# A change to a kernel

A Trainium2 kernel in raw Bass. Each change is traced through the code before it is run; then its result is given, and at the end why.

## The inputs

From the reference program:

~~~python
D_MODEL = 1024
BATCH = 1
SEQ = 256
DEPTH = 1
CHUNK = 64
PLE_DIM = 256
HEAD_DIM = 64
SWA_HEADS = 8
SWA_KV_HEADS = 2
SWA_GROUP = SWA_HEADS // SWA_KV_HEADS
WINDOW = 128
SWA_BLOCK = WINDOW
FOX_HEADS = 8
FOX_BLOCK = 128
D_FF = 4 * D_MODEL
N_BRANCH = 2
RMS_EPS = 1e-6
SWA_Q = SWA_HEADS * HEAD_DIM
SWA_KV = SWA_KV_HEADS * HEAD_DIM
FOX_W = FOX_HEADS * HEAD_DIM
GATE_W = N_BRANCH * D_MODEL
SPLIT_POINTS = tuple(np.cumsum([SWA_Q, SWA_KV, SWA_KV, FOX_W, FOX_W, FOX_W, FOX_HEADS]).tolist())
D_IN = SPLIT_POINTS[-1] + GATE_W
N_HEADS_A = 8
HEAD_DIM_A = 64
ROT_DIM = HEAD_DIM_A // 4
ROPE_THETA = 500000.0
N_HEADS_IDX = 8
HEAD_DIM_IDX = 64
TOPK_MAX = 256
Q_BLOCK = 128
N_HEADS_R = 4
HEAD_DIM_RK = 128
HEAD_DIM_RV = 256
RET_CHUNK = 128
RET_THETA = 10000.0
D_FF_2 = 2816
NORM_EPS = 1e-6
NEG = -1e30
D_IN_2 = sum(SPLIT_SIZES)
_drawn_inputs = setup_inputs
def setup_inputs(seed=0):
    out = dict(first_inputs(seed))
    for name, value in second_inputs(seed + 1).items():
        if name != "x":
            out[name + "_2"] = value
    return out
def setup_inputs(seed=0):
    import zlib
    import numpy as np
    out = dict(_drawn_inputs(seed))
    spreads = {}
    factors = {'g_mix': 6.805,
     'swa_sinks': 8.0,
     'g_mlp': 3.138,
     'g_ple': 132.809,
     'g_final': 2.716,
     'b_ada_2': 4.975,
     'norm1_w_2': 8.0,
     'gn_w_2': 8.0,
     'norm2_w_2': 8.0,
     'final_norm_w_2': 24.104}
    for name, (base, spread) in spreads.items():
        noise = np.random.default_rng([zlib.crc32(name.encode()), seed]).standard_normal(out[name].shape)
        drawn = base * np.exp(spread * noise) if base else spread * noise
        out[name] = __import__('jax').numpy.asarray(drawn.astype(out[name].dtype))
    for name, factor in factors.items():
        out[name] = (out[name] * factor).astype(out[name].dtype)
    return out
~~~

## The kernel

This version passes the check below. Parts that the changes do not touch are left out, as marked.

~~~python
from contextlib import ExitStack
import numpy as np
import concourse.bass as bass
from concourse import mybir
P = 128
F32 = mybir.dt.float32
F32R = mybir.dt.float32r
BF16 = mybir.dt.bfloat16
ALU = mybir.AluOpType
ACT = mybir.ActivationFunctionType
AX = mybir.AxisListType
SEQ = 256
TILES = SEQ // P
D = 1024
KT = D // P
HD = 64
HEADS = 8
EPS = 1e-6
BIG = 1e30
LO_ROW = 64
# ... lines 21 to 28 left out
KEYS = P + SEQ
# ... lines 30 to 39 left out
C_SWA = 128
C_CAUSAL = C_SWA + KEYS
C_UPPER = C_CAUSAL + KEYS
C_COS_A = C_UPPER + P
# ... lines 44 to 50 stand in the diff
    c[:, C_IDENT:C_IDENT + P] = np.eye(P)
    for t, (k0, k1) in enumerate(TILE_KEYS):
        k = np.arange(k1 - k0)[None, :]
        a = q + t * P
# ... lines 55 to 60 stand in the diff
        ang = np.arange(SEQ, dtype=np.float32)[:, None] * inv[None, :]
        h = dim // 2
# ... lines 63 to 74 left out
SIGNALS = {
# ... lines 76 to 79 left out
    "ada_rows_in": "the modulation's rows, 128 columns a partition", "stored": "parts of the output written",
    "hi_done": "ACT: units' upper halves", "lo_done": "DVE: units' lower halves, the raw slot is free",
# ... lines 82 to 88 stand in the diff
    "half_done": "DVE: rstd / 2", "nr8_done": "DVE: -rstd / 8", "h_done": "DVE: quarters of the residual",
    "hg_done": "DVE: quarters of residual * g_final", "y_ready": "DVE: the blocks' outputs (2, then 4)",
    "evac": "ACT: chunks out of their banks", "roped": "DVE: chunks rotated", "natT_bank": "PE: banks of transposed q, k",
# ... lines 92 to 116 left out
    def add(self, loads, slot=None):
# ... lines 118 to 129 left out
def build(nc, x, p, g_mix, w_in, b_forget, swa_sinks, w_br_swa, w_br_fox, w_mix_out, g_mlp, w_ff1, w_ff2,
# ... lines 131 to 160 left out
        for kk in range(4):
            st.add([(0, 512, wide(ff2, 4 * (j - 1) + kk))])
    U_FFE = len(st.slot)
    for kk in range(4):
        st.add([(0, 512, wide(ff2, 4 * (FF_CHUNKS - 1) + kk))])
    U_PP = len(st.slot)
    for kk in range(2):
# ... lines 168 to 207 left out
    with ExitStack() as ctx:
        def sb(name, shape, dt=F32):
            return ctx.enter_context(nc.sbuf_tensor(name, shape, dt))
        sems = {name: ctx.enter_context(nc.semaphore(name)) for name in SIGNALS}
        def sem(name):
            return sems[name]
# ... lines 214 to 219 left out
        sT_lo = sb("sT_lo", [P, KT, SEQ], F32R)
        h = sb("h", [P, TILES, D])
        nat = sb("nat", [P, 2, TILES, 512])
# ... lines 223 to 245 stand in the diff
            at[0] += n
            assert at[0] <= 768
# ... lines 248 to 252 left out
        neg_half = sm(8).rearrange("p (k t) -> p k t", t=2)
        half_rstd = sm(4).rearrange("p (k t) -> p k t", t=2)
        sink = sm(8)
        nsink = sm(8)
        bf = sm(8)
        rmin = sm(48).rearrange("p (n t) -> p n t", t=2)
# ... lines 259 to 277 left out
        def z(c0, *dims):
            n = int(np.prod(dims))
            assert c0 + n <= Z.shape[1]
            v = Z[:, c0:c0 + n]
            if len(dims) == 2:
# ... lines 283 to 298 stand in the diff
        pg = z(8 * D, TILES, D)
        g_row = z(12800, D)
        pp0 = z(6 * D, 512)
        ada_rows = z(6 * D + 512, 512)[0:8, :]
# ... lines 303 to 325 stand in the diff
        block = ctx.enter_context(nc.Block())
        def spans(u):
            return max(d + n for d, n, _ in st.loads[u])
        @block.sync
        def _(sp):
# ... lines 331 to 336 left out
            sp.dma_start(cst[:, C_IDENT:C_IDENT + P], consts[:, C_IDENT:C_IDENT + P]).then_inc(sem("ident_in"), 16)
# ... lines 338 to 342 left out
            sp.dma_start(cst[:, P:], consts[:, P:]).then_inc(sem("consts_in"), 16)
# ... lines 344 to 374 left out
            for t in range(TILES):
                for half in range(2):
                    sp.wait_ge(sem("y_ready"), TILES + 2 * t + half + 1)
# ... lines 378 to 381 left out
        def _(pool):
            pool.dma_start(vrows[0:8, :], g_mix[0].rearrange("(k p) -> k p", p=P)).then_inc(sem("g_mix_in"), 16)
            pool.dma_start(sink, swa_sinks.partition_broadcast(P).rearrange("p a n -> p (a n)")).then_inc(sem("sinks_in"), 16)
            pool.dma_start(bf, b_forget.partition_broadcast(P).rearrange("p a n -> p (a n)")).then_inc(sem("forget_in"), 16)
            roots = [0]
            def root(k, n=1, t0=0, t1=TILES):
                roots[0] += 1
# ... lines 389 to 402 stand in the diff
            root(1)
            with pool.Fori(1, KT) as kt:
# ... lines 405 to 409 left out
            for i, v in enumerate((2, 5)):
                part = ada_acc[0:1, v * D:(v + 1) * D]
                nc.gpsimd.tensor_tensor(part, part, gate_b[0:1, i, :], ALU.add).then_inc(sem("gate_bias_added"), 1)
            root(2)
# ... lines 414 to 419 stand in the diff
                pool.wait_ge(sem("gvar"), i + 1)
                nc.gpsimd.tensor_tensor(grstd[:, i, :], gvar[:, i, :], neg_half[:, 0, :], ALU.pow).then_inc(sem("grstd"), 1)
            pool.wait_ge(sem("mixed_done"), 8)
            pool.dma_start(grow2, final_norm_w_2[None, :].partition_broadcast(P).rearrange("p a n -> p (a n)")).then_inc(sem("grow2_in"), 16)
# ... lines 424 to 427 left out
        def _(act):
            done = [0]
            def split_hi(u, n, landed_at, used_at):
# ... lines 431 to 433 left out
                nc.scalar.activation(w_hi[:, u % SPLIT, :, 0:n], raw[:, st.slot[u], :, 0:n], ACT.Copy).then_inc(hi_done, 1)
# ... lines 435 to 455 left out
            def squares(k, half, ready, count, src=None, tiles=range(TILES)):
                src = h if src is None else src
                for t in tiles:
# ... lines 459 to 462 left out
                    nc.scalar.activation(junk[:, :], src[:, t, 512 * half:512 * half + 512], ACT.Square, scale=D ** -0.5,
                                         accum_out=sq[:, k, half, t:t + 1]).then_inc(sem("squares"), 1)
# ... lines 465 to 474 stand in the diff
                last.then_inc(sem("exp_done"), 1)
            def head_pt(n):
                act.wait_ge(sem("pt_done"), n + 1)
                if n >= 2:
                    act.wait_ge(sem("pv_done"), n - 1)
                nc.scalar.activation(probT[:, n % 2, :], B[:, 6, 0:KEYS], ACT.Copy).then_inc(sem("pt_copied"), 1)
            def head_out_hi(m, kt):
                act.wait_ge(sem("pv_done"), 2 * m + 2)
                nc.scalar.activation(sT_hi[:, kt, :], B[:, 7, (m % 2) * SEQ:(m % 2 + 1) * SEQ], ACT.Copy).then_inc(sem("aT_hi"), 1)
            def to_nat(k, t, src, scale, dst=None):
                return nc.scalar.activation(nat[:, k % 2, t, 0:512] if dst is None else dst, src, ACT.Copy, scale=scale)
            act.wait_ge(sem("vec_T"), 1)
            nc.scalar.activation(vec[:, 0:8], B[:, 7, 0:8], ACT.Copy).then_inc(sem("vec_done"), 1)
# ... lines 488 to 497 left out
            nc.scalar.activation(vec[:, 8:], B[:, 7, 8:V_ROWS], ACT.Copy).then_inc(sem("vec_done"), 1)
            act.wait_ge(units_used, 4)
            for t in range(TILES):
                r = rstd[:, 0, t:t + 1]
# ... lines 502 to 508 stand in the diff
                split_to(4 * c + 3 + AHEAD)
                act.wait_ge(units_used, 4 * c + 4)
                if 2 <= c < 4:
                    act.wait_ge(sem("natT_bank"), 2 * c - 3)
                for t in range(TILES):
# ... lines 514 to 520 stand in the diff
                if c == 1:
                    act.wait_ge(sem("f_logit"), 1)
                    nc.scalar.activation(fa, fz, ACT.Abs).then_inc(sem("f_act"), 1)
                    act.wait_ge(sem("f_act"), 1)
                    nc.scalar.activation(fa, fa, ACT.Exp, scale=-1.0).then_inc(sem("f_act"), 1)
                    act.wait_ge(sem("f_act"), 2)
# ... lines 527 to 534 stand in the diff
                if n < 16 and n % 4 == 3:
                    c = 5 + n // 4
# ... lines 537 to 555 left out
            nc.scalar.activation(ctmp, vec[:, V_C:V_C + 8], ACT.Tanh, scale=0.5).then_inc(sem("c_tanh"), 1)
# ... lines 557 to 561 left out
            def relu2(j_done):
                for t in range(TILES):
                    nc.scalar.activation(nat[:, 0, t, :], B[:, t, :], ACT.Relu, scale=rstd[:, 1, t:t + 1]).then_inc(sem("relu"), 1)
# ... lines 565 to 610 left out
            def ple_gate(half):
                if half == 0:
                    act.wait_ge(units_used, U_PG + 4)
                for t in range(TILES):
# ... lines 615 to 618 left out
                    nc.scalar.activation(pg[:, t, 512 * half:512 * half + 512], B[:, 4 + 2 * half + t, :], ACT.Tanh,
                                         scale=half_rstd[:, 1, t:t + 1]).then_inc(sem("pg_exp"), 1)
# ... lines 621 to 642 left out
            def gate_rows(i):
                act.wait_ge(sem("gate_sum"), i + 1)
                nc.scalar.activation(gate_b[:, i // 2, 512 * (i % 2):512 * (i % 2) + 512], B[:, 4 + i, :], ACT.Copy,
                                     scale=0.5).then_inc(sem("gate_b"), 1)
# ... lines 647 to 655 left out
            act.wait_ge(sem("y_ready"), TILES)
            for q in range(60):
# ... lines 658 to 660 left out
                if q % 4 == 3:
                    act.wait_ge(units_used, u + 1)
                    if c in (2, 3, 5, 6):
                        act.wait_ge(sem("natT_bank"), {2: 9, 3: 10, 5: 12, 6: 14}[c])
                    for t in range(TILES):
                        bank = B[:, 2 * (c % 2) + t, :]
                        if c == 1:
                            for dup in range(2):
                                to_nat(1, t, bank[:, 0:HD], 1.0, nat[:, 1, t, dup * HD:(dup + 1) * HD])
                            last = to_nat(1, t, bank[:, HD:HD + 8], HEADS ** -0.5, iw[:, t, :])
# ... lines 671 to 677 stand in the diff
                            last = nc.scalar.activation(gr[:, t, 512 * (c - 9):512 * (c - 8)], bank, ACT.Tanh, scale=0.5)
                        else:
# ... lines 680 to 683 left out
                if 13 <= q < 21:
# ... lines 685 to 688 left out
                    nc.scalar.activation(prob[:, i % 2, :], B[:, 4 + i % 2, 0:KEYS], ACT.Relu).then_inc(sem("index_relu"), 1)
# ... lines 690 to 695 left out
                if q >= 47 and (q - 47) % 3 == 0 and (q - 47) // 3 < R_HEADS:
# ... lines 697 to 700 left out
                    for t in range(TILES):
                        last = nc.scalar.activation(nat[:, i % 2, t, 0:R_DV], B[:, 6 + i % 2, t * R_DV:(t + 1) * R_DV], ACT.Identity,
                                                    scale=grstd[:, i, t:t + 1], bias=gshift[:, i, t:t + 1])
# ... lines 704 to 722 left out
            def ffn_tanh(par):
                nc.scalar.activation(ffn_gate[:, par, :].rearrange("p (t n) -> p t n", t=2), B[:, 0:2, 0:256], ACT.Tanh,
                                     scale=0.5).then_inc(sem("ffn_tanh"), 1)
# ... lines 726 to 750 left out
        def _(dve):
            done = [0]
            chain = [0]
            def link(ins):
                chain[0] += 1
                ins.then_inc(sem("dve_chain"), 1)
                dve.wait_ge(sem("dve_chain"), chain[0])
            def split_to(u_last):
                for u in range(done[0], u_last + 1):
                    dve.wait_ge(hi_done, u + 1)
                    n = spans(u)
                    nc.vector.tensor_tensor(w_lo[:, u % SPLIT, :, 0:n], raw[:, st.slot[u], :, 0:n],
                                            w_hi[:, u % SPLIT, :, 0:n].bitcast(F32), ALU.subtract).then_inc(lo_done, 1)
# ... lines 764 to 782 left out
            def copy_T(k, dst, banks, n):
                for i, b in enumerate(banks):
                    dve.wait_ge(sem("natT_bank"), natb[0] + 1)
                    last = nc.vector.tensor_copy(dst[:, 2 * i:2 * i + n, :], B[:, b, 0:n * SEQ].rearrange("p (k n) -> p k n", k=n))
# ... lines 787 to 799 stand in the diff
                if swa:
                    link(nc.vector.tensor_tensor(psum_e[:, n, :], psum_e[:, n, :], esink[:, n, :], ALU.add))
                link(nc.vector.reciprocal(rden[:, n, :], psum_e[:, n, :]))
# ... lines 803 to 805 left out
            def head_out_lo(m, kt):
                dve.wait_ge(sem("aT_hi"), m + 1)
                nc.vector.tensor_tensor(sT_lo[:, kt, :], B[:, 7, (m % 2) * SEQ:(m % 2 + 1) * SEQ],
                                        sT_hi[:, kt, :].bitcast(F32), ALU.subtract).then_inc(sem("aT_lo"), 1)
            nc.vector.memset(zero_r[:, :].bitcast(F32), 0.0)
            nc.vector.memset(one_row[:, :].bitcast(F32), 0.0).then_inc(sem("zeros"), 1)
            dve.wait_ge(sem("zeros"), 1)
# ... lines 813 to 822 left out
            nc.vector.tensor_scalar(half_rstd[:, 0, :], rstd[:, 0, :], 0.5, None, ALU.mult).then_inc(sem("half_done"), 1)
# ... lines 824 to 835 stand in the diff
            last.then_inc(sem("tables"), 1)
            dve.wait_ge(sem("sinks_in"), 16)
            nc.vector.tensor_scalar(nsink, sink, -1.0, None, ALU.mult).then_inc(sem("nsink"), 1)
            dve.wait_ge(sem("nsink"), 1)
            dve.wait_ge(sem("forget_in"), 16)
            dve.wait_ge(sem("evac"), 1)
            for t in range(TILES):
# ... lines 843 to 865 stand in the diff
                    head_out_lo(n // 2 - 2, n // 2 - 2)
            def gate_branch(g, half, bank):
                for t in range(TILES):
                    v = gates[:, t, g, 512 * half:512 * half + 512]
                    nc.vector.scalar_tensor_tensor(v, v, 1.0, B[:, bank + t, :], ALU.add, ALU.mult).then_inc(sem("gated"), 1)
            def merge(half, count):
                for t in range(TILES):
                    dve.wait_ge(sem("gated"), count + t + 1)
                    nc.vector.tensor_tensor(nat[:, half, t, :], gates[:, t, 0, 512 * half:512 * half + 512],
                                            gates[:, t, 1, 512 * half:512 * half + 512], ALU.add).then_inc(sem("mixed_done"), 1)
            def add_h(t, half, bank, factor=1.0):
                v = h[:, t, 512 * half:512 * half + 512]
                nc.vector.scalar_tensor_tensor(v, B[:, bank, :], factor, v, ALU.mult, ALU.add).then_inc(sem("h_done"), 1)
# ... lines 879 to 956 left out
            dve.wait_ge(sem("g_row_in"), 16)
# ... lines 958 to 964 left out
            def add_ple(half, tiles):
                for t in tiles:
# ... lines 967 to 969 left out
                    hv = h[:, t, 512 * half:512 * half + 512]
# ... lines 971 to 1016 left out
            nc.vector.tensor_scalar(vec[:, V_GN:V_GN + 8], vec[:, V_GN:V_GN + 8], 0.5, None, ALU.mult).then_inc(sem("gn_half"), 1)
# ... lines 1018 to 1023 left out
            for t in range(TILES):
                nc.vector.tensor_scalar(h[:, t, :], pg[:, t, :], rstd[:, 3, t:t + 1], None, ALU.mult).then_inc(sem("y_ready"), 1)
# ... lines 1026 to 1039 left out
            def rope_full(k):
                v = nat[:, k % 2, :, :].rearrange("p t (h d) -> p t h d", d=R_DK)
                tab = [cst[:, c:c + P].rearrange("p (t d) -> p t d", t=2)[:, :, None, :].to_broadcast([P, 2, R_HEADS, 64]) for c in (C_COS_R, C_SIN_R)]
# ... lines 1043 to 1056 stand in the diff
                if q in (24, 28):
                    dve.wait_ge(sem("evac"), 9 + c)
# ... lines 1059 to 1070 left out
                if q in TOP_ROUNDS:
                    i = TOP_ROUNDS.index(q)
                    if i == 0:
                        dve.wait_ge(sem("index_sum"), HEADS)
# ... lines 1075 to 1078 left out
                    for t, (k0, k1) in enumerate(TILE_KEYS):
                        last = nc.vector.match_replace(work[:, k0:k1], top8[:, t, :], src[:, k0:k1], TAKEN)
                    link(last)
                if q == 31:
# ... lines 1083 to 1089 stand in the diff
                    head_out_lo((q - 37) // 2 + 8, (q - 37) // 2)
                if q in (40, 44):
                    dve.wait_ge(sem("evac"), 9 + c)
                    for t in range(TILES):
                        v = gr[:, t, 512 * (c - 10):512 * (c - 9)]
                        nc.vector.scalar_tensor_tensor(v, v, 1.0, B[:, 2 * ((c - 1) % 2) + t, :], ALU.add, ALU.mult).then_inc(sem("gr_done"), 1)
                if q >= 44 and (q - 44) % 3 == 0 and (q - 44) // 3 < R_HEADS:
# ... lines 1097 to 1101 left out
                    nc.vector.tensor_tensor(prob[:, i % 2, :], B[:, 4 + i % 2, 0:KEYS], decay[:, i, :], ALU.mult).then_inc(sem("decayed"), 1)
# ... lines 1103 to 1134 left out
            def add_gated(t, half, bank, g, i):
# ... lines 1136 to 1139 left out
                hv = h[:, t, 512 * half:512 * half + 512]
# ... lines 1141 to 1207 left out
            def final_norm(t):
                dve.wait_ge(sem("rstd_done"), 6 + t)
                for half in range(2):
                    hv = h[:, t, 512 * half:512 * half + 512]
                    nc.vector.scalar_tensor_tensor(hv, hv, rstd[:, 6, t:t + 1], grow2[:, 512 * half:512 * half + 512], ALU.mult,
                                                   ALU.mult).then_inc(sem("y_ready"), 1)
# ... lines 1214 to 1224 left out
        def _(pe):
# ... lines 1226 to 1229 left out
            def unit_pair(u, xh, xl, kt0, banks, first, last, n=None):
                n = spans(u) if n is None else n
                s = u % SPLIT
                for kk in range(2):
                    for t in range(TILES):
                        rows = slice(t * P, (t + 1) * P)
# ... lines 1236 to 1238 left out
            def last_unit(u, xh, xl, kt0, banks):
                s = u % SPLIT
                for t in range(TILES):
                    rows = slice(t * P, (t + 1) * P)
# ... lines 1243 to 1246 left out
            def unit_wide(u, xh, xl, kt, banks, first, last):
                s = u % SPLIT
                for t in range(TILES):
                    rows = slice(t * P, (t + 1) * P)
# ... lines 1251 to 1254 left out
            def transposes(banks, src, name, nk=2):
                for i, b in enumerate(banks):
                    for kk in range(nk):
# ... lines 1258 to 1265 stand in the diff
                    pe.wait_ge(sem("pt_copied"), n)
# ... lines 1267 to 1282 stand in the diff
            pe.wait_ge(sem("x_in0"), 32)
            transposes((0, 1), lambda t, k: h[:, t, k * P:(k + 1) * P], "wt_done")
            pe.wait_ge(sem("x_in1"), 32)
            transposes((2, 3), lambda t, k: h[:, t, (4 + k) * P:(5 + k) * P], "wt_done")
            for c in range(5):
                banks = (2 * (c % 2), 2 * (c % 2) + 1)
# ... lines 1289 to 1298 left out
                if c == 0:
                    pe.wait_ge(sem("vectors_in"), 112)
                    pe.wait_ge(sem("vec_done"), 1)
                    nc.tensor.transpose(B[:, 7, 0:V_ROWS], vrows[0:V_ROWS, :], ident[0:V_ROWS, 0:V_ROWS]).then_inc(sem("vec_T"), 1)
                if c >= 1:
                    k = c - 1
                    pe.wait_ge(sem("evac"), c)
                    if k:
                        pe.wait_ge(sem("natT_copied"), k)
# ... lines 1308 to 1311 left out
                if c == 2:
# ... lines 1313 to 1317 left out
                    nc.tensor.matmul(B[0:LO_ROW + HEADS, 7, P:SEQ], lf[:, 1, :], upper, start=False, stop=True).then_inc(sem("cum_done"), 1)
            for n in range(2 * HEADS + 4):
# ... lines 1320 to 1336 left out
                if n < 16:
                    if n == 0:
                        pe.wait_ge(sem("tables"), 1)
# ... lines 1340 to 1373 stand in the diff
                pe.wait_ge(lo_done, u + 1)
                unit_pair(u, sT_hi, sT_lo, 4 + 2 * (i % 2), ((4, 5), (6, 7))[i // 2], i % 2 == 0, i % 2 == 1)
# ... lines 1376 to 1461 left out
            for i in range(4):
                g, c0 = i // 2, 512 * (i % 2)
# ... lines 1464 to 1481 left out
            NAT_T = {7: (4, (6, 7), 2), 11: (5, (6,), 1), 15: (6, (6, 7), 2), 19: (7, (6, 7), 2), 27: (8, (6, 7), 2), 31: (9, (6, 7), 2)}
            for q in range(60):
# ... lines 1484 to 1493 left out
                if q in NAT_T:
                    k, banks, nk = NAT_T[q]
# ... lines 1496 to 1498 left out
                    pe.wait_ge(sem("natT_copied"), k)
                    transposes(banks, lambda t, kk: nat[:, k % 2, t, kk * P:(kk + 1) * P], "natT_bank", nk)
                if 13 <= q < 21:
                    i = q - 13
                    if i == 0:
# ... lines 1504 to 1534 stand in the diff
                    if i >= 2:
                        pe.wait_ge(sem("decayed"), i - 1)
# ... lines 1537 to 1539 left out
                if q >= 46 and (q - 46) % 3 == 0 and (q - 46) // 3 < R_HEADS:
# ... lines 1541 to 1551 left out
                    nc.tensor.matmul(o[:, R_DV:2 * R_DV], w[:, SEQ:KEYS], v1, start=False, stop=True).then_inc(sem("av_done"), 1)
# ... lines 1553 to 1616 left out
            for t in range(TILES):
                rows = slice(t * P, (t + 1) * P)
# ... lines 1619 to 1643 left out
~~~

## The check

Each version is built for the chip and then run in the instruction-level simulator with its race detector on. The run must end, and the outputs must be finite and agree with the reference within bounds. A version can fail by a data race, a semaphore race, a deadlock, NaN or inf, wrong values, a read of memory that it has not written, or a refusal by the build. The simulator fills memory that was never written with NaN and refuses most reads of bytes that still belong to an earlier tile.

## Change 1, to the kernel above

~~~diff
--- before.py
+++ after.py
@@ -44,7 +44,8 @@
 C_SIN_A = C_COS_A + 16
 C_COS_R = C_SIN_A + 16
 C_SIN_R = C_COS_R + P
-C_COLS = C_SIN_R + P
+C_SLOPE = C_SIN_R + P
+C_COLS = C_SLOPE + HEADS // 2
 def constants():
     q = np.arange(P)[:, None]
     c = np.zeros((P, C_COLS), np.float32)
@@ -55,6 +56,7 @@
         chunk = a // 64 - k // 64
         c[:, C_SWA + k0:C_SWA + k1] = np.where((chunk >= 0) & (chunk <= 2), np.abs(a - k), FAR)
         c[:, C_CAUSAL + k0:C_CAUSAL + k1] = np.where(k <= a, 0.0, BIG)
+    c[:, C_SLOPE:C_COLS] = 2.0 ** (2 * np.arange(HEADS // 2)[None, :] + 1 + q // HD)
     c[:, C_UPPER:C_UPPER + P] = q <= np.arange(P)[None, :]
     for dim, theta, c0, s0 in ((16, 500000.0, C_COS_A, C_SIN_A), (R_DK, 10000.0, C_COS_R, C_SIN_R)):
         inv = (np.float32(1.0) / (np.float32(theta) ** (np.arange(0, dim, 2, dtype=np.float32) / np.float32(dim)))).astype(np.float32)
@@ -82,7 +84,7 @@
     "units_used": "PE: units' products done, the split slot is free", "last_first_tile": "PE: first tile of rows of a stage's last unit",
     "vec_T": "PE: vectors as columns", "vec_done": "ACT: their copies", "ones": "DVE: ones", "zeros": "DVE: zeros under the one-row table",
     "lf_zero": "DVE: zeros under the forget logs", "tables": "DVE: float32r tables", "nsink": "DVE: minus the sinks",
-    "neg_half": "Pool: exponent -1/2", "dve_chain": "DVE: results that its next instruction reads",
+    "neg_half": "Pool: exponent -1/2", "pads_zero": "Pool: zeros beside the heads' keys and values", "dve_chain": "DVE: results that its next instruction reads",
     "wt_done": "PE: banks transposed", "wt_hi": "ACT: their upper halves", "wt_lo": "DVE: their lower halves, the bank is free",
     "affine": "DVE: modulated contraction tiles", "affine_lo": "DVE: lower halves of modulated pairs",
     "squares": "ACT: sums of squares", "ms_done": "DVE: mean squares", "rstd_done": "Pool: rstd", "rstd_id": "DVE: diag(rstd), a tile of rows each",
@@ -223,23 +225,21 @@
         junk = sb("junk", [P, 512], BF16)
         cst = sb("cst", [P, C_COLS])
         zero_r = sb("zero_r", [P, P], F32R)
-        identr = sb("identr", [P, P], F32R)
-        slope_id = sb("slope_id", [P, HEADS, P], F32R)
         rstd_id = sb("rstd_id", [P, TILES, P])
-        swa_dist = sb("swa_dist", [P, KEYS], F32R)
-        causal_r = sb("causal_r", [P, KEYS], F32R)
+        selected = sb("selected", [P, KEYS])
         one_row = sb("one_row", [P, 16], F32R)
         pick = sb("pick", [LO_ROW + HEADS, HEADS, P], F32R)
-        cum = sb("cum", [LO_ROW + HEADS, 2, SEQ], F32R)
+        cum = sb("cum", [LO_ROW + HEADS, SEQ], F32R)
         ones_r = sb("ones_r", [P, P], F32R)
         vrows = sb("vrows", [P, P])
         vec = sb("vec", [P, V_ROWS])
         small = sb("small", [P, 768])
         gate_b = sb("gate_b", [P, 2, D])
-        Z = sb("Z", [P, 15360])
+        Z = sb("Z", [P, 16768])
         ones = ones_r[:, :].bitcast(F32)
         ident = cst[:, C_IDENT:C_IDENT + P]
         causal = cst[:, C_CAUSAL:C_CAUSAL + KEYS]
+        distance = cst[:, C_SWA:C_SWA + KEYS]
         upper = cst[:, C_UPPER:C_UPPER + P]
         at = [0]
         def sm(n):
@@ -283,16 +283,17 @@
                 v = v.rearrange("p (a b) -> p a b", a=dims[0])
             if len(dims) == 3:
                 v = v.rearrange("p (a b c) -> p a b c", a=dims[0], b=dims[1])
+            assert len(dims) <= 3
             return v
         prob = z(0, 2, KEYS)
         probT = z(768, 2, KEYS)
         qaT = z(1536, 4, SEQ)
-        kaT = z(2560, 2, SEQ)
-        va = z(3072, TILES, P)
-        qbT = z(3328, 4, SEQ)
-        kbT = z(4352, 4, SEQ)
-        vb = z(5376, TILES, 512)
-        gates = z(6400, TILES, 2, D)
+        ka_pad = z(2560, 2, 2, SEQ)
+        va_pad = z(3584, TILES, 5 * HD)
+        qbT = z(4224, 4, SEQ)
+        kb_pad = z(5248, 4, 2, SEQ)
+        vb_pad = z(7296, TILES, 17 * HD)
+        gates = z(9472, TILES, 2, D)
         ada_acc = z(0, 6 * D)
         ada_raw = z(6 * D, 4, 1536)
         p_sb = z(6 * D + 6144, TILES, SEQ)
@@ -303,23 +304,24 @@
         ada_hi, ada_lo = (v[:, :, :].rearrange("p k n -> p (k n)") for v in (xT_hi, xT_lo))
         ADA_PARTS = [((0, 0, 2 * D),), ((0, 3 * D, 2 * D),), ((0, 2 * D, D), (D, 5 * D, D))]
         iqT = z(1536, 4, SEQ)
-        ikT = z(2560, 1, SEQ)
-        score = z(2816, KEYS)
-        work = z(3200, KEYS)
+        ik_pad = z(2560, 1, 2, SEQ)
+        score = z(3072, KEYS)
+        work = z(3456, KEYS)
         decay = z(1536, R_HEADS, KEYS)
-        qsT = z(3584, 4, SEQ)
-        ksT = z(4608, 4, SEQ)
-        vs = z(5632, TILES, 512)
-        qrT = z(6656, 4, SEQ)
-        krT = z(7680, 4, SEQ)
-        vr = z(8704, TILES, D)
-        gr = z(10752, TILES, D)
-        gates2 = {(0, 0): z(3584, TILES, 512), (0, 1): z(4608, TILES, 512), (1, 0): z(5632, TILES, 512), (1, 1): z(12800, TILES, 512)}
-        temp = z(13824, 3, 512)
+        qsT = z(3840, 4, SEQ)
+        ks_pad = z(4864, 4, 2, SEQ)
+        vs_pad = z(6912, TILES, 17 * HD)
+        qrT = z(9088, 4, SEQ)
+        krT = z(10112, 4, SEQ)
+        vr = z(11136, TILES, D)
+        gr = z(13184, TILES, D)
+        gates2 = {(0, 0): z(3840, TILES, 512), (0, 1): z(4864, TILES, 512), (1, 0): z(5888, TILES, 512), (1, 1): z(15232, TILES, 512)}
+        temp = z(15232, 3, 512)
         grow2 = z(10752, D)
         ffn_gate = z(0, 2, 2 * 256)
         ffn_hid = z(1024, 2, 2 * 256)
-        selected = swa_dist
+        def values(pad):
+            return pad[:, :, HD:].rearrange("p t (h d) -> p t h d", d=2 * HD)[:, :, :, 0:HD]
         B = ctx.enter_context(nc.psum_tensor("B", [P, 8, 512], F32))
         landed = [ctx.enter_context(nc.semaphore(f"landed{i}")) for i in range(RAW)]
         hi_done, lo_done, units_used = sem("hi_done"), sem("lo_done"), sem("units_used")
@@ -389,14 +391,20 @@
                 pool.wait_ge(sem("ms_done"), roots[0])
                 nc.gpsimd.tensor_tensor(rstd[:, k:k + n, t0:t1], ms[:, k:k + n, t0:t1], neg_half[:, :, t0:t1][:, 0:n], ALU.pow)\
                     .then_inc(sem("rstd_done"), 1)
+            def zero(pad):
+                nc.gpsimd.memset(pad, 0.0).then_inc(sem("pads_zero"), 1)
             nc.gpsimd.memset(neg_half, -0.5).then_inc(sem("neg_half"), 1)
+            zero(ka_pad[:, :, :, :])
+            zero(va_pad[:, :, :])
+            zero(kb_pad[:, :, :, :])
+            zero(vb_pad[:, :, :])
             pool.wait_ge(sem("neg_half"), 1)
             root(0)
-            pool.dma_start(g_row, g_final[None, :].partition_broadcast(P).rearrange("p a n -> p (a n)")).then_inc(sem("g_row_in"), 16)
             for i, v in enumerate((2, 5)):
                 pool.dma_start(gate_b[0:1, i, :], b_ada_2[None, v * D:(v + 1) * D]).then_inc(sem("gate_bias_in"), 16)
             pool.wait_ge(sem("mixed_done"), 4)
             pool.dma_start(p_sb, p[0, 0].rearrange("(t p) n -> p t n", p=P)).then_inc(sem("p_in"), 16)
+            pool.dma_start(g_row, g_final[None, :].partition_broadcast(P).rearrange("p a n -> p (a n)")).then_inc(sem("g_row_in"), 16)
             wa = w_ada_2.rearrange("(k p) n -> p k n", p=P)
             for q in range(4):
                 pool.dma_start(ada_raw[:, q, :], wa[:, 0, 1536 * q:1536 * (q + 1)]).then_inc(sem(f"ada_in{q}"), 16)
@@ -414,6 +422,10 @@
             pool.wait_ge(sem("ada_rows_out"), 1)
             pool.dma_start(vrows[0:32, :], ada_rows.rearrange("r (k n) -> r k n", n=P)).then_inc(sem("ada_rows_in"), 16)
             root(3, 2)
+            pool.wait_ge(sem("y_ready"), TILES)
+            zero(ik_pad[:, :, :, :])
+            zero(ks_pad[:, :, :, :])
+            zero(vs_pad[:, :, :])
             pool.wait_ge(sem("selected"), 1)
             pool.dma_start(decay.rearrange("p r n -> p (r n)"), decay_dram).then_inc(sem("decay_in"), 16)
             for i in range(R_HEADS):
@@ -465,10 +477,8 @@
                     squared_so_far[0] += 1
             def head_exp(n, swa):
                 act.wait_ge(sem("rmin_done"), n + 1)
-                if n >= 2:
-                    act.wait_ge(sem("pt_done"), n - 1)
                 for t, (k0, k1) in enumerate(TILE_KEYS):
-                    last = nc.scalar.activation(prob[:, n % 2, k0:k1], B[:, 4 + n % 2, k0:k1], ACT.Exp, scale=-1.0,
+                    last = nc.scalar.activation(prob[:, n % 2, k0:k1], prob[:, n % 2, k0:k1], ACT.Exp, scale=-1.0,
                                                 bias=rmin[:, n, t:t + 1], accum_out=psum_e[:, n, t:t + 1])
                 if swa:
                     last = nc.scalar.activation(esink[:, n, :], rmin[:, n, :], ACT.Exp, bias=sink[:, n:n + 1])
@@ -502,7 +512,9 @@
                 for dup in range(2):
                     to_nat(0, t, B[:, t, 0:P].rearrange("p (g d) -> p g d", g=2), r,
                            nat[:, 0, t, 0:2 * P].rearrange("p (g u d) -> p g u d", g=2, u=2)[:, :, dup, :])
-                to_nat(0, t, B[:, t, P:2 * P], r, va[:, t, :])
+                if t == 0:
+                    act.wait_ge(sem("pads_zero"), 2)
+                to_nat(0, t, B[:, t, P:2 * P].rearrange("p (h d) -> p h d", d=HD), r, values(va_pad)[:, t, :, :])
                 last = to_nat(0, t, B[:, t, 2 * P:2 * P + 8], r, fz[:, t, :])
             last.then_inc(sem("evac"), 1)
             for c in range(1, 5):
@@ -514,7 +526,8 @@
                     bank = B[:, 2 * (c % 2) + t, :]
                     r = rstd[:, 0, t:t + 1]
                     if c == 4:
-                        last = to_nat(c, t, bank, r, vb[:, t, :])
+                        act.wait_ge(sem("pads_zero"), 4)
+                        last = to_nat(c, t, bank.rearrange("p (h d) -> p h d", d=HD), r, values(vb_pad)[:, t, :, :])
                     else:
                         last = to_nat(c, t, bank, nr8[:, t:t + 1] if c < 3 else r)
                 last.then_inc(sem("evac"), 1)
@@ -527,8 +540,7 @@
                     nc.scalar.activation(fa, fa, ACT.Ln, bias=1.0).then_inc(sem("f_act"), 1)
                 if c == 3:
                     act.wait_ge(sem("cum_done"), 1)
-                    nc.scalar.activation(cum[:, 0, :], B[0:LO_ROW + HEADS, 7, 0:SEQ], ACT.Copy)
-                    nc.scalar.activation(cum[:, 1, :], B[0:LO_ROW + HEADS, 7, 0:SEQ], ACT.Copy, scale=-1.0).then_inc(sem("cum_hi"), 1)
+                    nc.scalar.activation(cum[:, :], B[0:LO_ROW + HEADS, 7, 0:SEQ], ACT.Copy).then_inc(sem("cum_hi"), 1)
             for n in range(2 * HEADS + 4):
                 u = 20 + n
                 split_to(u + AHEAD)
@@ -671,7 +683,8 @@
                         elif c in (0, 2, 3, 5, 6):
                             last = to_nat((0, 1, 0, 1, 0, 0, 1)[c], t, bank, {0: HD ** -0.5, 2: -HD ** -0.5}.get(c, 1.0))
                         elif c == 4:
-                            last = to_nat(0, t, bank, 1.0, vs[:, t, :])
+                            act.wait_ge(sem("pads_zero"), 7)
+                            last = to_nat(0, t, bank.rearrange("p (h d) -> p h d", d=HD), 1.0, values(vs_pad)[:, t, :, :])
                         elif c in (7, 8):
                             last = to_nat(0, t, bank, 1.0, vr[:, t, 512 * (c - 7):512 * (c - 6)])
                         elif c in (9, 10):
@@ -787,13 +800,29 @@
                     natb[0] += 1
                 last.then_inc(sem("natT_copied"), 1)
             natb = [0]
-            def head_min(n, swa):
+            def copy_T_scaled(k, dst, banks, factors):
+                for i, b in enumerate(banks):
+                    dve.wait_ge(sem("natT_bank"), natb[0] + 1)
+                    for kk in range(2):
+                        m = 2 * i + kk
+                        last = nc.vector.tensor_scalar(dst[:, m, :], B[:, b, kk * SEQ:(kk + 1) * SEQ], factors[:, m:m + 1], None, ALU.mult)
+                    natb[0] += 1
+                last.then_inc(sem("natT_copied"), 1)
+            def copy_T_halves(k, dst, banks, n, zeros):
+                dve.wait_ge(sem("pads_zero"), zeros)
+                for i, b in enumerate(banks):
+                    dve.wait_ge(sem("natT_bank"), natb[0] + 1)
+                    for e, rows in enumerate((slice(0, HD), slice(HD, P))):
+                        last = nc.vector.tensor_copy(dst[rows, 2 * i:2 * i + n, e, :], B[rows, b, 0:n * SEQ].rearrange("p (k n) -> p k n", k=n))
+                    natb[0] += 1
+                last.then_inc(sem("natT_copied"), 1)
+            def head_min(n, table, slope=1.0, floor=BIG):
                 dve.wait_ge(sem("scores_done"), n + 1)
+                if n >= 2:
+                    dve.wait_ge(sem("pt_done"), n - 1)
                 for t, (k0, k1) in enumerate(TILE_KEYS):
-                    last = nc.vector.tensor_reduce(rmin[:, n, t:t + 1], B[:, 4 + n % 2, k0:k1], AX.X, ALU.min)
-                if swa:
-                    link(last)
-                    last = nc.vector.tensor_scalar(rmin[:, n, :], rmin[:, n, :], nsink[:, n:n + 1], None, ALU.min)
+                    last = nc.vector.tensor_tensor_reduce(prob[:, n % 2, k0:k1], B[:, 4 + n % 2, k0:k1], table[:, k0:k1], slope, floor,
+                                                          ALU.add, ALU.min, rmin[:, n, t:t + 1])
                 last.then_inc(sem("rmin_done"), 1)
             def head_norm(n, swa):
                 dve.wait_ge(sem("exp_done"), n + 1)
@@ -824,12 +853,8 @@
             nc.vector.tensor_scalar(nr8, rstd[:, 0, :], -HD ** -0.5, None, ALU.mult).then_inc(sem("nr8_done"), 1)
             split_to(AHEAD + 2)
             dve.wait_ge(sem("consts_in"), 16)
-            nc.vector.tensor_copy(identr[:, :], ident)
-            nc.vector.tensor_copy(swa_dist[:, :], cst[:, C_SWA:C_SWA + KEYS])
-            nc.vector.tensor_copy(causal_r[:, :], causal)
             split_to(AHEAD + 3)
             for i in range(HEADS):
-                nc.vector.tensor_scalar(slope_id[:, i, :], ident, 2.0 ** -(i + 1), None, ALU.mult)
                 nc.vector.tensor_copy(pick[0:LO_ROW, i, :], cst[0:LO_ROW, C_IDENT + i:C_IDENT + i + 1].to_broadcast([LO_ROW, P]))
                 low = C_IDENT + LO_ROW + i
                 last = nc.vector.tensor_copy(pick[LO_ROW:LO_ROW + HEADS, i, :], cst[LO_ROW:LO_ROW + HEADS, low:low + 1].to_broadcast([HEADS, P]))
@@ -843,23 +868,29 @@
                 last = nc.vector.tensor_tensor(fz[:, t, :], fz[:, t, :], bf, ALU.add)
             last.then_inc(sem("f_logit"), 1)
             split_to(7 + AHEAD)
-            copy_T(0, kaT, (4,), 2)
+            copy_T_halves(0, ka_pad, (4,), 2, 1)
             dve.wait_ge(sem("f_act"), 3)
             dve.wait_ge(sem("lf_zero"), 1)
             for row in (0, LO_ROW):
                 nc.vector.scalar_tensor_tensor(lf[:, :, row:row + HEADS], fz, 0.0, fa, ALU.min, ALU.subtract).then_inc(sem("log_f"), 1)
-            for k, dst in ((1, qaT), (2, qbT), (3, kbT)):
+            for k in (1, 2, 3):
                 split_to(4 * k + 7 + AHEAD)
-                copy_T(k, dst, (4, 5), 2)
+                if k == 1:
+                    copy_T_scaled(1, qaT, (4, 5), cst[:, C_SLOPE:C_COLS])
+                elif k == 2:
+                    copy_T(2, qbT, (4, 5), 2)
+                else:
+                    copy_T_halves(3, kb_pad, (4, 5), 2, 3)
                 if k == 2:
                     dve.wait_ge(sem("cum_hi"), 1)
                     low = slice(LO_ROW, LO_ROW + HEADS)
-                    link(nc.vector.tensor_tensor(cum[low, 0, :], B[low, 7, 0:SEQ], cum[low, 0, :].bitcast(F32), ALU.subtract))
-                    nc.vector.tensor_scalar(cum[low, 1, :], cum[low, 0, :].bitcast(F32), -1.0, None, ALU.mult).then_inc(sem("cum_lo"), 1)
+                    nc.vector.tensor_tensor(cum[low, :], B[low, 7, 0:SEQ], cum[low, :].bitcast(F32), ALU.subtract).then_inc(sem("cum_lo"), 1)
             for n in range(2 * HEADS + 4):
                 split_to(20 + n + AHEAD)
-                if n < 16:
-                    head_min(n, n < HEADS)
+                if n < HEADS:
+                    head_min(n, distance, 2.0 ** -(n + 1), nsink[:, n:n + 1])
+                elif n < 16:
+                    head_min(n, causal)
                 if 0 <= n - 1 < 16:
                     head_norm(n - 1, n - 1 < HEADS)
                 if n >= 4 and n % 2 == 0 and n < 20:
@@ -1043,14 +1074,16 @@
                 rotate(v[:, :, :, 0:64], v[:, :, :, 64:128], *tab, (2, R_HEADS, 64))
             TOP_ROUNDS = (21, 22, 23, 25, 26, 27, 29, 30)
             ROPE = {4: (4, HEADS), 8: (5, 2), 12: (6, HEADS), 16: (7, HEADS)}
-            COPY = {8: (4, iqT, (6, 7), 2), 12: (5, ikT, (6,), 1), 16: (6, qsT, (6, 7), 2), 20: (7, ksT, (6, 7), 2),
-                    28: (8, qrT, (6, 7), 2), 32: (9, krT, (6, 7), 2)}
+            COPY = {8: (4, iqT, (6, 7), 2), 16: (6, qsT, (6, 7), 2), 28: (8, qrT, (6, 7), 2), 32: (9, krT, (6, 7), 2)}
+            COPY_HALVES = {12: (5, ik_pad, (6,), 1, 5), 20: (7, ks_pad, (6, 7), 2, 6)}
             for q in range(60):
                 u = U_IN2 + q
                 split_to(u + AHEAD)
                 c = q // 4
                 if q in COPY:
                     copy_T(*COPY[q])
+                if q in COPY_HALVES:
+                    copy_T_halves(*COPY_HALVES[q])
                 if q in ROPE:
                     dve.wait_ge(sem("evac"), 9 + c)
                     rope(*ROPE[q])
@@ -1083,7 +1116,9 @@
                     link(nc.vector.tensor_scalar(work, work, TAKEN / 2, BIG, ALU.is_gt, ALU.mult))
                     nc.vector.tensor_tensor(selected[:, :], work, causal, ALU.max).then_inc(sem("selected"), 1)
                 if 33 <= q < 41:
-                    head_min(q - 17, False)
+                    if q == 33:
+                        dve.wait_ge(sem("selected"), 1)
+                    head_min(q - 17, selected)
                 if 34 <= q < 42:
                     head_norm(q - 18, False)
                 if q in (37, 39, 41, 43):
@@ -1258,8 +1293,6 @@
                         for t in range(TILES):
                             m = nc.tensor.transpose(B[:, b, kk * SEQ + t * P:kk * SEQ + (t + 1) * P], src(t, 2 * i + kk), ident)
                     m.then_inc(sem(name), 1)
-            def head_slices(n):
-                return 64 * (n % 2), 64 * (n % 2) + 64, (n % HEADS) // 2
             def head_pt(n):
                 pe.wait_ge(sem("probs_done"), n + 1)
                 if n:
@@ -1267,16 +1300,16 @@
                 for i, (k0, q0) in enumerate(((0, 0), (P, P), (2 * P, 2 * P))):
                     m = nc.tensor.transpose(B[:, 6, i * P:(i + 1) * P], prob[:, n % 2, k0:k0 + P], ident)
                 m.then_inc(sem("pt_done"), 1)
-            def head_pv(n, v, c0):
+            def head_pv(n, pad, hv):
                 pe.wait_ge(sem("pt_copied"), n + 1)
-                m_ = n // 2
-                if n % 2 == 0 and m_ >= 1:
+                m_, odd = n // 2, n % 2
+                if not odd and m_ >= 1:
                     pe.wait_ge(sem("aT_lo"), m_)
-                p0 = 64 * (n % 2)
+                c0 = 2 * HD * hv + (0 if odd else HD)
                 f0 = (m_ % 2) * SEQ
-                nc.tensor.matmul(B[p0:p0 + 64, 7, f0:f0 + SEQ], v[:, 0, c0:c0 + HD], probT[:, n % 2, 0:SEQ], start=True, stop=False)
-                nc.tensor.matmul(B[p0:p0 + 64, 7, f0 + P:f0 + SEQ], v[:, 1, c0:c0 + HD], probT[:, n % 2, SEQ:KEYS],
-                                 start=False, stop=True).then_inc(sem("pv_done"), 1)
+                nc.tensor.matmul(B[:, 7, f0:f0 + SEQ], pad[:, 0, c0:c0 + P], probT[:, odd, 0:SEQ], start=not odd, stop=False)
+                nc.tensor.matmul(B[:, 7, f0 + P:f0 + SEQ], pad[:, 1, c0:c0 + P], probT[:, odd, SEQ:KEYS],
+                                 start=False, stop=bool(odd)).then_inc(sem("pv_done"), 1)
             pe.wait_ge(sem("ident_in"), 16)
             pe.wait_ge(sem("g_mix_in"), 16)
             nc.tensor.transpose(B[:, 7, 0:8], vrows[0:8, :], ident[0:8, 0:8]).then_inc(sem("vec_T"), 1)
@@ -1340,34 +1373,24 @@
                         pe.wait_ge(sem("natT_copied"), 4)
                         pe.wait_ge(sem("cum_lo"), 1)
                     if n >= 2:
-                        pe.wait_ge(sem("exp_done"), n - 1)
-                    p0, p1, kq = head_slices(n)
-                    if n < HEADS:
-                        qT, kT, kk = qaT, kaT, n // 4
-                    else:
-                        qT, kT, kk = qbT, kbT, kq
+                        pe.wait_ge(sem("rmin_done"), n - 1)
+                    swa, pair_ = n < HEADS, (n % HEADS) // 2
+                    qT = qaT if swa else qbT
+                    keys = ka_pad[:, n // 4, n % 2, :] if swa else kb_pad[:, pair_, n % 2, :]
                     for t, (k0, k1) in enumerate(TILE_KEYS):
                         s = B[:, 4 + n % 2, k0:k1]
-                        rows = slice(t * P, (t + 1) * P)
-                        nc.tensor.matmul(s, qT[p0:p1, kq, rows], kT[p0:p1, kk, 0:k1 - k0], start=True, stop=False)
-                        if n < HEADS:
-                            m = nc.tensor.matmul(s, slope_id[:, n, :], swa_dist[:, k0:k1], start=False, stop=True)
-                        else:
-                            hh = n - HEADS
-                            nc.tensor.matmul(s, pick[:, hh, :], cum[:, 0, 0:k1 - k0], start=False, stop=False)
-                            for kb in range(k0, k1, P):
-                                nc.tensor.matmul(B[:, 4 + n % 2, kb:kb + P], cum[:, 1, rows], pick[:, hh, :],
-                                                 start=False, stop=False)
-                            m = nc.tensor.matmul(s, identr[:, :], causal_r[:, k0:k1], start=False, stop=True)
+                        m = nc.tensor.matmul(s, qT[:, pair_, t * P:(t + 1) * P], keys[:, 0:k1 - k0], start=True, stop=swa)
+                        if not swa:
+                            m = nc.tensor.matmul(s, pick[:, n - HEADS, :], cum[:, 0:k1 - k0], start=False, stop=True)
                     m.then_inc(sem("scores_done"), 1)
                 if 0 <= n - 2 < 16:
                     head_pt(n - 2)
                 if 0 <= n - 3 < 16:
                     k = n - 3
                     if k < HEADS:
-                        head_pv(k, va, HD * (k // 4))
+                        head_pv(k, va_pad, k // 4)
                     else:
-                        head_pv(k, vb, HD * (k - HEADS))
+                        head_pv(k, vb_pad, k - HEADS)
             pe.wait_ge(sem("aT_lo"), 8)
             for i in range(4):
                 u = U_BR + 4 + i
@@ -1504,31 +1527,27 @@
                         pe.wait_ge(sem("natT_copied"), 6)
                     if i >= 2:
                         pe.wait_ge(sem("index_relu"), i - 1)
-                    p0 = 64 * (i % 2)
                     for t, (k0, k1) in enumerate(TILE_KEYS):
-                        m = nc.tensor.matmul(B[:, 4 + i % 2, k0:k1], iqT[p0:p0 + 64, i // 2, t * P:(t + 1) * P],
-                                             ikT[p0:p0 + 64, 0, 0:k1 - k0], start=True, stop=True)
+                        m = nc.tensor.matmul(B[:, 4 + i % 2, k0:k1], iqT[:, i // 2, t * P:(t + 1) * P],
+                                             ik_pad[:, 0, i % 2, 0:k1 - k0], start=True, stop=True)
                     m.then_inc(sem("index_done"), 1)
                 if 33 <= q < 41:
                     n = q - 17
                     if n == 16:
-                        pe.wait_ge(sem("selected"), 1)
                         pe.wait_ge(sem("index_relu"), HEADS)
                         pe.wait_ge(sem("natT_copied"), 8)
                     else:
-                        pe.wait_ge(sem("exp_done"), n - 1)
-                    p0, p1, kq = head_slices(n)
+                        pe.wait_ge(sem("rmin_done"), n - 1)
                     for t, (k0, k1) in enumerate(TILE_KEYS):
-                        s = B[:, 4 + n % 2, k0:k1]
-                        nc.tensor.matmul(s, qsT[p0:p1, kq, t * P:(t + 1) * P], ksT[p0:p1, kq, 0:k1 - k0], start=True, stop=False)
-                        m = nc.tensor.matmul(s, identr[:, :], selected[:, k0:k1], start=False, stop=True)
+                        m = nc.tensor.matmul(B[:, 4 + n % 2, k0:k1], qsT[:, (n % HEADS) // 2, t * P:(t + 1) * P],
+                                             ks_pad[:, (n % HEADS) // 2, n % 2, 0:k1 - k0], start=True, stop=True)
                     m.then_inc(sem("scores_done"), 1)
                 if 35 <= q < 43:
                     if q == 35:
                         pe.wait_ge(sem("natT_copied"), 10)
                     head_pt(q - 19)
                 if 36 <= q < 44:
-                    head_pv(q - 20, vs, HD * (q - 36))
+                    head_pv(q - 20, vs_pad, q - 36)
                 if q >= 44 and (q - 44) % 3 == 0 and (q - 44) // 3 < R_HEADS:
                     i = (q - 44) // 3
                     pe.wait_ge(sem("exp_done"), 24)
~~~

### Trace

1. Hunks in order.
- `C_SLOPE` adds four columns to `cst`, holding 2^(2m+1+q//64). `pads_zero` is a new semaphore.
- `identr`, `slope_id`, `swa_dist` and `causal_r` go; `selected` becomes its own SBUF tensor; `cum` loses a copy; `Z` grows to 16768.
- The `z(...)` map moves: padded keys and values, `gates`, the layer-2 buffers, `temp`.
- Pool gains memsets (four early, three after `y_ready`), and the `g_row` DMA moves.
- `head_exp` now reads `prob`. ACT writes values through `values(pad)`. `cum` is a single copy.
- DVE gets `copy_T_scaled`, `copy_T_halves`, and a `head_min` using `tensor_tensor_reduce`.
- PE gets full-partition score and PV matmuls, and waits `rmin_done` in place of `exp_done`.

2. Space. Per partition: `Z` +5632, `selected` +1536, `cst` +16. Removed: 512 + 4096 + 1536 + 1536 + 1024 = 8704. The net is -1520 bytes, so it fits if the earlier version did.

3. Layer-1 map: `ka_pad` 2560–3584, `va_pad` 3584–4224 (2·320), `qbT` –5248, `kb_pad` –7296, `vb_pad` –9472 (2·1088), `gates` –13568. No printed neighbours overlap. `g_row` at 12800–13824 now overlaps `gates`. Does its DMA land on live gates? It follows `pool.wait_ge(sem("mixed_done"), 4)`, and `merge` increments that only after reading `gates`: two halves by two tiles give 4. That wait covers `p_sb` (12288–12800) too.

4. Layer-2 map: `ik_pad` 2560–3072, `score` –3456, `work` –3840, `qsT` –4864, `ks_pad` –6912, `vs_pad` –9088, `qrT` –10112, `krT` –11136, `vr` –13184, `gr` –15232, `temp` 15232–16768. `gates2[(1,1)]` is also 15232–16256, so it now shares bytes with `temp`. Can both be live? Gate chunks start after c = 10, so (1,1) is the last, near q = 59. The named `ROPE` entries end at q = 16, and the Q/K copies at q = 28 and 32 follow rotation. Other uses of `temp`, and the ACT wait before the gate write, are left out; the printed lines show no joint lifetime. `decay` 1536–3072 covers `ik_pad`, but its DMA follows `selected`, which follows the index products.

5. Late memsets: `pool.wait_ge(sem("y_ready"), TILES)` stands before them. `vs_pad` covers part of `pg` (8192–10240); DVE's `y_ready` instructions are the printed readers of `pg`, so as far as printed that closes. `ks_pad` also covers `pp0`, read by DVE earlier in its order as far as printed. It and `vs_pad` cover `ada_rows` (6656–7168), read by the `vrows` DMA, and `ik_pad` and `ks_pad` cover pieces of `ada_acc`. No printed Pool line waits `ada_rows_in`. DVE does work on `vec` (`gn_half`) before `y_ready`, and the lines around it that would carry the `vec` chain are left out. This stays a possible race without a printed proof either way.

6. Zero counts. Pool makes 1 `ka`, 2 `va`, 3 `kb`, 4 `vb`, then 5 `ik`, 6 `ks`, 7 `vs`. The waits are: `copy_T_halves(0,…,1)`, ACT 2 for `va`, 3 for `kb`, 4 for `vb`, 5 at q=12, 6 at q=20, ACT 7 at c=4. All match. One engine increments, so no wait can be met by another source. PE sees the zeros through `natT_copied`, `evac` and `pt_copied`. GPSIMD touches only SBUF here.

7. Half copies: rows 0–63 go to `e=0` and 64–127 to `e=1`, in and out on the same partitions. `ka` is duplicated per group, so `ka_pad[:, n//4, n%2, :]` holds KV head n//4 in the half that matches `qaT[:, n//2]`. For n=5: group 1, upper half, q pair 2. Correct. `natb` advances once per bank, as in `copy_T`.

8. Values: `pad[:, :, HD:]` has 256 or 1024 columns, giving 2 or 8 blocks of 128, with value hv at 64+128hv. In `head_pv`, even c0 = 128hv+64 puts value then zeros; odd c0 = 128hv puts zeros then value. The last even slice, hv=7, would end at 960+128 = 1088, the exact width.

9. PV accumulation in bank 7. The even head starts with `start=True` over 256 columns, and the odd head adds with `start=False`. The Trainium skill's PSUM page says `first_mm` clears the bits of the whole bank in the quadrants written. Could another start fall between even and odd? The printed intervening work is scores in banks 4/5 and transposes in bank 6; the unit matmuls of those trips are left out. The next even start clears the older half's bits only, after that group ended, and it waits `aT_lo` ≥ m_, so ACT and DVE have left the bank.

10. Scores arithmetic. `copy_T_scaled` gives head n's rows 2^(n+1): m=0 rows 0–63 get 2, rows 64–127 get 4; m=3 gets 128 and 256. With (in0 + table)·slope the reduction yields s + 2^-(n+1)·distance, and the initial `nsink` replaces the removed `min`. The operand order reads as sum, scale, then min into the accumulator; the skill does not document this instruction's arguments. One operand is PSUM and one SBUF, which is legal. For the FoX heads the dropped -cum(q) is constant along a row, so softmax is unchanged.

11. Ring on `prob` and banks. n=0,1: no `pt_done` wait. n=2: DVE waits `pt_done` 1, and PE at trip 2 does scores(2) after `rmin_done` 1, then `head_pt(0)` after `probs_done` 1, which DVE gave in trip 1. No cycle. n=15 waits `pt_done` 14, of the same form. ACT's dropped wait is implied by `rmin_done`, since DVE waited before writing `prob`. ACT no longer reads banks 4/5, so `rmin_done` n-1 frees them.

12. Layer 2, n=16: PE waits `index_relu` 8 and `natT_copied` 8; DVE at q=33 waits `selected`, so the removed PE wait is replaced. DVE passed `index_sum` at q=21, before overwriting `prob`. n=17 relies on the same waits, and n=18 waits `rmin_done` 17. `exp_done` 24 at q=44 implies DVE's bank reads are over.

13. `cum`: ACT writes all rows and signals `cum_hi`; DVE rewrites rows 64–71 from bank 7 and signals `cum_lo`, which PE awaits at n=0. The removed `link` served only the deleted negated copy. `pick` still signals `tables`.

14. Weighing. Every printed change is paired with its wait, and the index arithmetic agrees. The riskiest new accesses are the late Pool memsets over old modulation storage; `pool.wait_ge(sem("y_ready"), TILES)` is the closing line, with the `ada_rows` part resting on omitted code. The `temp` overlay is a lesser doubt. The forecast is a pass, with a data race the likeliest alternative.

Verdict before the run: it passes the check (chance of passing: 77 in 100).

### Result

The version passed the check. It also gave the right result on a Trainium2 chip.

## Why change 1 passed

A near version failed with a data race:

~~~text
RaceCondition: Serialization hazard (Pool instruction with Q7 core 4 writing SBUF partitions 64-79 then Pool instruction with Q7 core 0 writing SBUF partitions 64-79): the earlier instruction is Pool instruction #8 and engine Pool is only synchronized with Pool instructions through #4 when the current instruction issues; two Q7 cores both reading, or both writing, the same 16 SBUF partitions at the same time can corrupt data and hang the Pool engine (seen on trn2 hardware). Make the Pool engine wait for the earlier instruction's completion before it issues the current one.
Earlier instruction:
[cut]
~~~

From that version to this one:

~~~diff
--- before.py
+++ after.py
@@ -392,21 +392,18 @@
                 nc.gpsimd.tensor_tensor(rstd[:, k:k + n, t0:t1], ms[:, k:k + n, t0:t1], neg_half[:, :, t0:t1][:, 0:n], ALU.pow)\
                     .then_inc(sem("rstd_done"), 1)
-            def zero_halves(keys):
-                nc.gpsimd.memset(keys[HD:, :, 0, :], 0.0)
-                nc.gpsimd.memset(keys[0:HD, :, 1, :], 0.0).then_inc(sem("pads_zero"), 1)
-            def zero_gaps(pad):
-                nc.gpsimd.memset(pad[:, :, :], 0.0).then_inc(sem("pads_zero"), 1)
+            def zero(pad):
+                nc.gpsimd.memset(pad, 0.0).then_inc(sem("pads_zero"), 1)
             nc.gpsimd.memset(neg_half, -0.5).then_inc(sem("neg_half"), 1)
-            zero_halves(ka_pad)
-            zero_gaps(va_pad)
-            zero_halves(kb_pad)
-            zero_gaps(vb_pad)
+            zero(ka_pad[:, :, :, :])
+            zero(va_pad[:, :, :])
+            zero(kb_pad[:, :, :, :])
+            zero(vb_pad[:, :, :])
             pool.wait_ge(sem("neg_half"), 1)
             root(0)
-            pool.dma_start(g_row, g_final[None, :].partition_broadcast(P).rearrange("p a n -> p (a n)")).then_inc(sem("g_row_in"), 16)
             for i, v in enumerate((2, 5)):
                 pool.dma_start(gate_b[0:1, i, :], b_ada_2[None, v * D:(v + 1) * D]).then_inc(sem("gate_bias_in"), 16)
             pool.wait_ge(sem("mixed_done"), 4)
             pool.dma_start(p_sb, p[0, 0].rearrange("(t p) n -> p t n", p=P)).then_inc(sem("p_in"), 16)
+            pool.dma_start(g_row, g_final[None, :].partition_broadcast(P).rearrange("p a n -> p (a n)")).then_inc(sem("g_row_in"), 16)
             wa = w_ada_2.rearrange("(k p) n -> p k n", p=P)
             for q in range(4):
@@ -427,7 +424,7 @@
             root(3, 2)
             pool.wait_ge(sem("y_ready"), TILES)
-            zero_halves(ik_pad)
-            zero_halves(ks_pad)
-            zero_gaps(vs_pad)
+            zero(ik_pad[:, :, :, :])
+            zero(ks_pad[:, :, :, :])
+            zero(vs_pad[:, :, :])
             pool.wait_ge(sem("selected"), 1)
             pool.dma_start(decay.rearrange("p r n -> p (r n)"), decay_dram).then_inc(sem("decay_in"), 16)
~~~

The riskiest place is the run of Pool memsets with no wait between them. Here each starts at partition 0 and spans all 128: `zero(ka_pad[:, :, :, :])` and its companions, after `nc.gpsimd.memset(neg_half, -0.5)`. Since cores are counted from the operand's start partition, partitions 64–79 always belong to core 4, which takes its own shares in order.

The near version used `nc.gpsimd.memset(keys[HD:, :, 0, :], 0.0)`. That starts at partition 64, so core 0 writes 64–79, which core 4 writes in a memset starting at 0. The message reports exactly that pair of cores, with Pool synchronized only through #4 while the earlier instruction is #8. It does not name the two instructions; likely they are the `neg_half` memset and the first `ka_pad` memset. Later in that version, `zero_halves(kb_pad)` after `zero_gaps(va_pad)` would repeat this order, and `zero_gaps(vs_pad)` after `zero_halves(ks_pad)` would reverse it, core 0 then core 4 on 64–79 (not run). The rule comes from the message; the GPSIMD page adds that consecutive Pool instructions are no barrier between cores.

The same diff moves the `g_row` DMA behind `pool.wait_ge(sem("mixed_done"), 4)`. `g_row` is 12800–13824 and `gates` 9472–13568, so the early DMA was likely a second race (not run).

The trace in hindsight. Step 3 closed the `g_row` overlap soundly, but no step traced Q7 core ownership across consecutive memsets, which the near version shows was the main danger. Step 6 checked counts, visibility to the readers and the memory type, not cores.

False words:
- Step 9, "clears the older half's bits only": the PSUM page says the whole 2 KiB bank in the written quadrants; harmless, since the earlier pair has ended.
- Step 11, "ACT no longer reads banks 4/5": true of `head_exp` only; the index Relu still reads `B[:, 4 + i % 2, 0:KEYS]`.
- Step 8, "The last even slice, hv=7": in `vb_pad` and `vs_pad` hv has the parity of the head, so hv=7 is an odd slice, 896–1024, and the last even one, hv=6, ends at 960. In `va_pad` an even head does take the last value, and its slice ends at 320, the exact width. Nothing overruns.

Steps 4, 5 and 9 rested partly on left-out lines. The pass leaves no reported race in the `ada_rows` and `temp` overlays, and confirms the `tensor_tensor_reduce` reading guessed in step 10.

To carry over. When back-to-back Pool memsets are added, compare their start partitions: a start of 64 after a memset that starts at 0 and runs past partition 63 hands the same 16 partitions to a different Q7 core, which needs a completion wait between them.
